# A change to a kernel

A Trainium2 kernel in raw Bass. Each change is traced through the code before it is run; then its result is given, and at the end why.

## The inputs

From the reference program:

~~~python
D_MODEL = 1024
BATCH = 1
SEQ = 512
DEPTH = 1
HEAD_DIM = 64
LRU_WIDTH = D_MODEL // 2
LRU_BLOCKS = 8
LRU_BLOCK_DIM = LRU_WIDTH // LRU_BLOCKS
CONV_WIDTH = 4
LRU_C = 8.0
NSA_HEADS = D_MODEL // 128
NSA_KV_HEADS = 2
NSA_GROUP = NSA_HEADS // NSA_KV_HEADS
NSA_WIDTH = NSA_HEADS * HEAD_DIM
NSA_KV_WIDTH = NSA_KV_HEADS * HEAD_DIM
CMP_LEN = 32
CMP_STRIDE = 16
SLC_LEN = 64
N_SELECT = 16
WINDOW = 512
SLC_Q_CHUNK = 32
FOX_HEADS = D_MODEL // 128
FOX_WIDTH = FOX_HEADS * HEAD_DIM
Q_BLOCK = 128
D_MIX = LRU_WIDTH + NSA_WIDTH + FOX_WIDTH
IN_SPLITS = (LRU_WIDTH, LRU_WIDTH,
             NSA_WIDTH, NSA_KV_WIDTH, NSA_KV_WIDTH, NSA_KV_WIDTH, NSA_KV_WIDTH, NSA_KV_WIDTH, NSA_KV_WIDTH,
             3 * NSA_HEADS, NSA_WIDTH,
             FOX_WIDTH, FOX_WIDTH, FOX_WIDTH, FOX_HEADS, FOX_WIDTH)
D_IN = sum(IN_SPLITS)
IN_OFFSETS = tuple(int(o) for o in np.cumsum(IN_SPLITS)[:-1])
NORM_EPS = 1e-6
NEG_INF = -1e30
FORCE_SCORE = 1e9
def setup_inputs(seed: int = 0) -> dict:
    key = jax.random.key(seed)
    ks = jax.random.split(key, 22)
    f32 = jnp.float32
    def nrm(k, shape, scale):
        return jax.random.normal(k, shape, f32) * scale
    L = DEPTH
    a0 = jax.random.uniform(ks[10], (L, LRU_WIDTH), f32, 0.9, 0.999)
    return {
        'x': nrm(ks[0], (BATCH, SEQ, D_MODEL), 1.0),
        'norm_g': 1.0 + nrm(ks[1], (L, D_MODEL), 0.1),
        'w_in': nrm(ks[2], (L, D_MODEL, D_IN), D_MODEL ** -0.5),
        'w_out': nrm(ks[3], (L, D_MIX, D_MODEL), D_MIX ** -0.5),
        'conv_w': nrm(ks[4], (L, CONV_WIDTH, LRU_WIDTH), CONV_WIDTH ** -0.5),
        'conv_b': nrm(ks[5], (L, LRU_WIDTH), 0.02),
        'lru_wa': nrm(ks[6], (L, LRU_BLOCKS, LRU_BLOCK_DIM, LRU_BLOCK_DIM), LRU_BLOCK_DIM ** -0.5),
        'lru_ba': nrm(ks[7], (L, LRU_WIDTH), 0.1),
        'lru_wx': nrm(ks[8], (L, LRU_BLOCKS, LRU_BLOCK_DIM, LRU_BLOCK_DIM), LRU_BLOCK_DIM ** -0.5),
        'lru_bx': nrm(ks[9], (L, LRU_WIDTH), 0.1),
        'lru_lambda': jnp.log(a0) - jnp.log1p(-a0),
        'nsa_q_g': 1.0 + nrm(ks[11], (L, HEAD_DIM), 0.1),
        'nsa_k_g': 1.0 + nrm(ks[12], (L, 3, HEAD_DIM), 0.1),
        'cmp_pe_k': nrm(ks[13], (L, CMP_LEN, HEAD_DIM), 0.1),
        'cmp_pe_v': nrm(ks[14], (L, CMP_LEN, HEAD_DIM), 0.1),
        'cmp_wk': nrm(ks[15], (L, CMP_LEN, HEAD_DIM, HEAD_DIM), (CMP_LEN * HEAD_DIM) ** -0.5),
        'cmp_wv': nrm(ks[16], (L, CMP_LEN, HEAD_DIM, HEAD_DIM), (CMP_LEN * HEAD_DIM) ** -0.5),
        'nsa_gate_b': nrm(ks[17], (L, 3 * NSA_HEADS), 0.1),
        'fox_q_g': 1.0 + nrm(ks[18], (L, HEAD_DIM), 0.1),
        'fox_k_g': 1.0 + nrm(ks[19], (L, HEAD_DIM), 0.1),
        'fox_f_b': 2.0 + nrm(ks[20], (L, FOX_HEADS), 0.5),
    }
def setup_inputs(seed=0):
    import zlib
    import numpy as np
    out = dict(_drawn_inputs(seed))
    spreads = {}
    factors = {'conv_b': 3.551,
     'lru_ba': 8.0,
     'lru_bx': 8.0,
     'nsa_q_g': 8.0,
     'nsa_k_g': 8.0,
     'cmp_pe_k': 8.0,
     'cmp_pe_v': 3.499,
     'nsa_gate_b': 8.0,
     'fox_q_g': 5.491,
     'fox_k_g': 5.369}
    for name, (base, spread) in spreads.items():
        noise = np.random.default_rng([zlib.crc32(name.encode()), seed]).standard_normal(out[name].shape)
        drawn = base * np.exp(spread * noise) if base else spread * noise
        out[name] = jnp.asarray(drawn.astype(out[name].dtype))
    for name, factor in factors.items():
        out[name] = (out[name] * factor).astype(out[name].dtype)
    return out
~~~

## The kernel

This version passes the check below. Parts that the changes do not touch are left out, as marked.

~~~python
from contextlib import ExitStack
import numpy as np
import concourse.bass as bass
from concourse import mybir
F32 = mybir.dt.float32
F32R = mybir.dt.float32r
BF16 = mybir.dt.bfloat16
ACT = mybir.ActivationFunctionType
ALU = mybir.AluOpType
AX = mybir.AxisListType
P = 128
SEQ, D = 512, 1024
HD = 64
KT = D // P
NT = SEQ // P
LRU_T = 512 // P
HEADS = 8
KVH = 2
GROUP = HEADS // KVH
CMP_LEN, CMP_STRIDE = 32, 16
N_CMP = (SEQ - CMP_LEN) // CMP_STRIDE + 1
CMP_PAD = 32
CONV = 4
D_MIX = 1536
# ... lines 25 to 39 stand in the diff
AHEAD = 3
T_LAG, V_LAG = 5, 7
VISITS = {0: (0,), 3: tuple(range(1, NT))}
TILES = (1, 2, 0, 0, 3, 1, 2, 3)
S_RING, P_RING, M_RING, R_RING = 4, 6, 8, 4
# ... lines 45 to 47 left out
COLS = {"u": 0, "zl": 512, "nq": 1024, "kc": 1536, "vc": 1664, "ks": 1792, "vs": 1920, "kw": 2048, "vw": 2176,
        "gl": 2304, "zn": 2328, "fq": 2840, "fk": 3352, "vf": 3864, "fl": 4376, "zf": 4384}
CH = {}
# ... lines 51 to 57 stand in the diff
IDENT, BLOCK, CAUSAL, CMPMASK, CONST_W = 0, P, 2 * P, 3 * P, 3 * P + NT * CMP_PAD
FIRST_Z = AT["zn", 0]
TAIL_AT = (AT["vc", 0], AT["vc", 0], AT["ks", 0], AT["ks", 0], AT["kw", 0], AT["nq", 0], AT["vn", 0], AT["vn", 0])
# ... lines 61 to 65 left out
def program(nc, xT, x_tok, w_in, w_out, chan, const, lru_w, cmp_w, out):
    ctx = ExitStack()
    with ctx:
        def sem(name):
            return ctx.enter_context(nc.semaphore(name))
        def sb(name, shape, dt=F32, where=ctx):
            return where.enter_context(nc.sbuf_tensor(name, shape, dt))
        raw = sb("raw", [P, RAW, D])
        wh = sb("wh", [P, HL, D], F32R)
        wl = sb("wl", [P, HL, D], F32R)
        cst = sb("cst", [P, CONST_W])
        chn = sb("chn", [P, CH_W])
        ident, block_mean = (cst[:, o:o + P] for o in (IDENT, BLOCK))
# ... lines 79 to 82 left out
        log_f = head_sel_f[96:96 + HEADS, :].bitcast(F32)
        c_parts = sb("c_parts", [96, SEQ], BF16)
# ... lines 85 to 91 stand in the diff
        work = sb("work", [P, SEQ])
        eps1 = sb("eps1", [P, 1])
        eps64 = sb("eps64", [P, 1])
        one1 = sb("one1", [P, 1])
        half_eps = sb("half_eps", [P, 2])
        csp = sb("csp", [P, 2, LRU_T])
        negmax = sb("negmax", [P, M_RING])
# ... lines 99 to 108 stand in the diff
        v_cmp = sb("v_cmp", [HD, KVH, CMP_PAD])
        v_blocks = sb("v_blocks", [P, KVH, GROUP * HD])
        cmp_stat = sb("cmp_stat", [P, 3, HEADS])
        with ExitStack() as v:
            xh = sb("xh", [P, KT, SEQ], F32R, v)
            xl = sb("xl", [P, KT, SEQ], F32R, v)
            with ExitStack() as m:
# ... lines 116 to 122 left out
                with ExitStack() as w:
                    x_raw = sb("x_raw", [P, KT, SEQ], F32, w)
                with ExitStack() as w:
                    u_pad = sb("u_pad", [P, LRU_T, SEQ + CONV - 1], F32, w)
                    xc = sb("xc", [P, LRU_T, SEQ], F32, w)
# ... lines 128 to 133 stand in the diff
                    probs = sb("probs", [P, P_RING - 2, SEQ], F32, w)
                    pT = sb("pT", [P, 2, 2, PT_W], F32, w)
# ... lines 136 to 145 left out
        bank = [ctx.enter_context(nc.psum_tensor(f"bank{i}", [P, SEQ], F32)) for i in range(8)]
        PROJ = (bank[6], bank[0], bank[1])
        AUX_A, AUX_B, MEAN = bank[2], bank[3], bank[4]
        NORM_W = bank[5]
        SCORE = (bank[4], bank[5], bank[6], bank[0])
        PT = (bank[7], bank[1])
        PTB = len(PT)
        OUT = (bank[2], bank[3])
# ... lines 154 to 156 left out
        raw_loaded = [sem(f"raw_loaded{i}") for i in range(RAW)]
        wh_ready, wl_ready, w_used = sem("wh_ready"), sem("wl_ready"), sem("w_used")
# ... lines 159 to 162 left out
        small_consts = sem("small_consts")
        proj_done, proj_read = sem("proj_done"), sem("proj_read")
        conv_first, conv_done = sem("conv_first"), sem("conv_done")
        lru_gates, lru_sig, lru_tau = sem("lru_gates"), sem("lru_sig"), sem("lru_tau")
        lam_act, csp_ready = sem("lam_act"), sem("csp_ready")
        zl_sig, zl_done, sel_ready = sem("zl_sig"), sem("zl_done"), sem("sel_ready")
# ... lines 169 to 175 stand in the diff
        k_cmp_n, k_cmp_hr, k_cmp_ready = sem("k_cmp_n"), sem("k_cmp_hr"), sem("k_cmp_ready")
        v_cmp_T, v_cmp_ready = sem("v_cmp_T"), sem("v_cmp_ready")
        sq_ready, norm_mean, norm_seed = sem("sq_ready"), sem("norm_mean"), sem("norm_seed")
        normed, h_ready, l_ready, stacked = sem("normed"), sem("h_ready"), sem("l_ready"), sem("stacked")
        cmp_s, cmp_shift, cmp_exp, cmp_p = sem("cmp_s"), sem("cmp_shift"), sem("cmp_exp"), sem("cmp_p")
        cmp_pT, cmp_pT_sb, cmp_o, cmp_o_read = sem("cmp_pT"), sem("cmp_pT_sb"), sem("cmp_o"), sem("cmp_o_read")
# ... lines 182 to 187 left out
        out_sum, out_ready, res_loaded, stored = sem("out_sum"), sem("out_ready"), sem("res_loaded"), sem("stored")
        def chain(eng, name):
            s, n = sem(name), [0]
            def link(ins):
                n[0] += 1
                ins.then_inc(s, 1)
# ... lines 194 to 200 stand in the diff
        def wait_bank(eng, unit):
            if unit >= len(PROJ):
                eng.wait_ge(proj_read, unit - len(PROJ) + 1)
# ... lines 204 to 231 left out
        PAIR_UNITS = 2 * NT
        NSA_UNITS, UNITS = HEADS * PAIR_UNITS, len(pairs) * PAIR_UNITS
# ... lines 234 to 271 left out
        def wait_pT(eng, u):
            if copied_by_act(u):
                eng.wait_ge(pT_act, sum(copied_by_act(x) for x in range(u + 1)))
            else:
                eng.wait_ge(pT_dve, sum(not copied_by_act(x) for x in range(u + 1)))
# ... lines 277 to 280 left out
        def probs_of(u, a, b):
            slot = u % P_RING
# ... lines 283 to 294 left out
        def _(sp):
            def load_w(c):
                if c >= N_STREAM:
# ... lines 298 to 305 stand in the diff
                sp.wait_ge(l_ready, n + 1)
                for s in range(2):
                    own, other = half_of(s), half_of(1 - s)
                    for plane in key_planes(c, s):
                        sp.dma_start(plane[other, :].bitcast(F32), plane[own, :].bitcast(F32)).then_inc(stacked, 16)
# ... lines 311 to 345 left out
            for n, t in enumerate(OUT_ORDER):
                for half in range(2):
                    cols = slice(half * 512, (half + 1) * 512)
# ... lines 349 to 352 left out
        def _(pool):
# ... lines 354 to 364 left out
            for k in POOL_SQUARES:
                pool.wait_ge(x_loaded[k], 16)
                nc.gpsimd.tensor_tensor(pool_square(k), x_raw[:, k, :], x_raw[:, k, :], ALU.mult).then_inc(x_sq_pool, 1)
            def scale_probs(first, last):
                for u in range(first, last):
                    group, h, b, t = unit(u)
# ... lines 371 to 377 stand in the diff
            for c in range(N_STREAM):
                if c == NSA_END + AHEAD:
                    pool.wait_ge(gates_ready, 1)
                    scale_probs(0, NSA_UNITS)
# ... lines 382 to 388 left out
                if 0 <= j < LRU_T:
                    pool.wait_ge(lru_sqrt, j + 1)
                    pool.wait_ge(lru_ix, j + 1)
                    nc.gpsimd.tensor_tensor(ig[:, j, :], ig[:, j, :], u_pad[:, j, 0:SEQ],
                                            ALU.mult).then_inc(lru_ixs, 1)
# ... lines 394 to 405 stand in the diff
                big = scale != 1.0
                link(act.activation(y, x, ACT.Ln, bias=(eps64 if big else eps1)[0:rows, :], scale=scale))
                link(act.activation(y, y, ACT.Exp, scale=-0.5))
                act.activation(y2, y, ACT.Square)
                return act.activation(w, x, ACT.Identity, bias=half_eps[0:rows, int(big):int(big) + 1],
                                      scale=-0.5 * scale)
            def before(c):
                kind, j = CHUNKS[c]
                if kind == "u":
                    act.wait_ge(proj_read, proj_units(c) + 1)
                    act.activation(xc[:, j, :], u_pad[:, j, 0:SEQ], ACT.Identity, bias=ch("conv_b", j),
                                   scale=ch("conv_w", j)).then_inc(conv_first, 1)
# ... lines 418 to 428 left out
            def after(c):
                kind, j = CHUNKS[c]
                if kind == "u":
# ... lines 432 to 434 left out
                    act.activation(tau[:, j, :], AUX_A[:, :], ACT.Sigmoid, bias=ch("ba", j)).then_inc(lru_sig, 1)
                    act.activation(ig[:, j, :], AUX_B[:, :], ACT.Sigmoid, bias=ch("bx", j)).then_inc(lru_sig, 1)
# ... lines 437 to 447 stand in the diff
                    n = nth_normed(c)
                    act.wait_ge(norm_mean, n + 1)
                    eighth = kind in ("nq", "fq")
# ... lines 451 to 454 left out
            def norm_high(c):
                kind, j = CHUNKS[c]
                if c in NORMED:
                    n = nth_normed(c)
                    act.wait_ge(normed, n + 1)
                    if kind == "fq" and j == 0:
                        act.wait_ge(s_ready, NSA_UNITS)
                    for s in range(2):
                        high, _ = operand_parts(c, s)
# ... lines 464 to 470 stand in the diff
                    if t == 0:
                        act.wait_ge(proj_read, unit)
# ... lines 473 to 480 stand in the diff
                if 1 <= i < 4:
                    act.wait_ge(y_ready, i)
                if i == 4:
                    act.wait_ge(av_done, NT * len(pairs))
                act.activation(z_gated(i), z_raw(i), ACT.Sigmoid).then_inc(z_sig, 1)
            def older_high(i):
                for e in older_outputs(i):
                    dst, src = output_tile(e)
# ... lines 489 to 521 left out
            for k in range(KT):
                act.wait_ge(x_loaded[k], 16)
                act.activation(xh[:, k, :], x_raw[:, k, :], ACT.Copy, scale=ch("norm_g", k)).then_inc(xh_ready, 1)
                if k == KT // 2:
                    split(0)
            split(1)
            act.wait_ge(x_sq_used, KT)
# ... lines 529 to 534 stand in the diff
                    act.wait_ge(cmp_shift, t + 1)
# ... lines 536 to 543 stand in the diff
                    norm_high(c - 1)
                read_tokens(c, MIDDLE, NT)
                if c == AT["kc", 0]:
                    act.wait_ge(lru_tau, LRU_T)
                    act.wait_ge(conv_done, LRU_T)
# ... lines 549 to 556 stand in the diff
                        act.activation(xc[:, j, :], xc[:, j, :], ACT.Exp, scale=-1.0).then_inc(lru_seed, 1)
                if c == AT["nq", 0]:
                    act.wait_ge(cmp_evac, 1)
                    act.activation(k_cmp_sq[:, :, :], k_cmp[:, :, :], ACT.Square).then_inc(cmp_sq, 1)
# ... lines 561 to 570 left out
            for c in range(NSA_END, FOX_END):
                norm_seeds(c - 1)
                split(c + AHEAD)
                before(c)
                read_tokens(c, 0, MIDDLE)
                norm_high(c - 1)
                read_tokens(c, MIDDLE, NT)
                if CHUNKS[c][0] == "zn":
                    z_gate(c)
            act.preload_act_table_set("natural_log_exp_and_others")
            attention(NSA_UNITS, UNITS)
            act.wait_ge(s_ready, UNITS)
            act.wait_ge(y_ready, 4)
            for c in range(FOX_END, N_IN):
# ... lines 585 to 594 left out
        def _(dve):
            link = chain(lambda: dve, "dve_chain")
            def ch(name, j=0):
                return chn[:, CH[name] + j:CH[name] + j + 1]
# ... lines 599 to 616 stand in the diff
                    if i == 0:
                        dve.wait_ge(l_ready, len(NORMED))
                    elif 2 <= i < 4:
                        dve.wait_ge(y_ready, i - 1)
                    elif i == 4:
                        dve.wait_ge(pT_ready, UNITS)
                else:
                    n = nth_normed(c)
# ... lines 625 to 631 stand in the diff
                    return
# ... lines 633 to 643 left out
            def split_low(c):
# ... lines 645 to 651 stand in the diff
                dve.tensor_tensor(y_lru[:, j, :], y_lru[:, j, :], sq[:, :], ALU.mult).then_inc(zl_done, 1)
                dve.wait_ge(zl_done, j + 1)
                dve.wait_ge(lru_h, j + 1)
                link(dve.tensor_tensor(y_lru[:, j, :], y_lru[:, j, :], u_pad[:, j, 0:SEQ], ALU.mult))
            def after(c):
                kind, j = CHUNKS[c]
                if c in NORMED:
# ... lines 659 to 662 left out
                    dve.scalar_tensor_tensor(qr[:, n % 2, :], qr[:, n % 2, :], ch(GAIN[kind]), std[:, :], ALU.mult,
                                             ALU.mult).then_inc(normed, 1)
                    for s in range(2):
                        high, low = operand_parts(c, s)
# ... lines 667 to 681 stand in the diff
                link(dve.tensor_copy(c_parts[0:HEADS, :], b))
                link(dve.tensor_tensor(b, b, c_parts[0:HEADS, :], ALU.subtract))
                link(dve.tensor_copy(mid, b))
# ... lines 685 to 694 stand in the diff
                    dve.wait_ge(lru_seed, j + 1)
                    dve.wait_ge(lru_ixs, j + 1)
                    link(dve.scalar_tensor_tensor(h, t, 1.0, d, ALU.add, ALU.mult))
                    link(dve.scalar_tensor_tensor(d, h, 2.0, d, ALU.subtract, ALU.mult))
# ... lines 699 to 713 left out
            def cmp_out(i):
                dve.wait_ge(cmp_prod, i + 1)
                dve.wait_ge(small_consts, 1)
                src = (AUX_A if i == 0 else AUX_B)[0:HD, 0:KVH * CMP_PAD].rearrange("p (g n) -> p g n", g=KVH)
# ... lines 718 to 734 left out
            def cmp_probs(t):
# ... lines 736 to 738 left out
                mx, sm, rc = (cmp_stat[:, i, :] for i in range(3))
# ... lines 740 to 749 left out
                dve.tensor_tensor(p3, p3, mx.unsqueeze(2).broadcast_to([P, HEADS, CMP_PAD]),
                                  ALU.subtract).then_inc(cmp_shift, 1)
# ... lines 752 to 762 stand in the diff
                dve.wait_ge(cmp_pT, t + 1)
# ... lines 764 to 767 left out
                dve.tensor_copy(std[:, 0:2 * P], PT[0][:, 0:2 * P]).then_inc(cmp_pT_sb, 1)
# ... lines 769 to 782 left out
            def older_low(i):
                for e in older_outputs(i):
                    dst, src = output_tile(e)
# ... lines 786 to 862 left out
            dve.tensor_scalar(csp[:, 0, :], csp[:, 0, :], 4.0, None, ALU.mult).then_inc(csp_ready, 1)
            dve.wait_ge(x_sq_used, KT)
# ... lines 865 to 867 left out
            dve.reciprocal(rstd_bc[:, :], rstd_bc[:, :]).then_inc(rstd_ready, 1)
# ... lines 869 to 884 stand in the diff
                    cmp_out(0)
                    pair_pe(1)
                if c == AT["nq", 2]:
# ... lines 888 to 895 left out
                if c == AT["nq", 3]:
# ... lines 897 to 903 stand in the diff
                after(c - 1)
# ... lines 905 to 925 left out
            for n, t in enumerate(OUT_ORDER):
                for half in range(2):
                    dve.wait_ge(out_sum, 2 * n + half + 1)
                    cols = slice(half * 512, (half + 1) * 512)
                    dve.tensor_tensor(y_out[:, t, cols], bank[2 * t + half][:, :], x_res[:, t, cols],
                                      ALU.add).then_inc(out_ready, 1)
        @block.tensor
        def _(pe):
            def project(c):
# ... lines 935 to 949 stand in the diff
                            pe.matmul(dst, xh[:, k, toks], lo[:, k], start=False, stop=False)
                            mm = pe.matmul(dst, xl[:, k, toks], hi[:, k], start=False, stop=(k == KT - 1))
                        mm.then_inc(proj_done, 1)
                        if t == 0:
                            head_mean(c - 1)
                    return
# ... lines 956 to 963 stand in the diff
                    if k == KT // 2 and c == AT["zl", 0]:
# ... lines 965 to 971 stand in the diff
                mm.then_inc(proj_done, 1)
# ... lines 973 to 987 left out
            def compress(i):
                pe.wait_ge(kv_pe_ready, i + 1)
                pe.wait_ge(cmp_w_loaded, 16)
                dst = (AUX_A if i == 0 else AUX_B)[0:HD, 0:KVH * CMP_PAD].rearrange("p (g n) -> p g n", g=KVH)
                for j in range(CMP_LEN // 2):
                    part = j // 8
                    mm = pe.matmul(dst[:, :, 0:N_CMP], cmp_w_sb[:, i, j, :],
# ... lines 995 to 1017 left out
            def cmp_values(t):
# ... lines 1019 to 1023 left out
                for i in range(HEADS // 2):
                    g, r = divmod(i, GROUP // 2)
                    mm = pe.matmul(OUT[t % 2][:, i * P:(i + 1) * P], v_blocks[:, g, r * P:(r + 1) * P],
                                   std[:, g * P:(g + 1) * P], start=True, stop=True)
                mm.then_inc(cmp_o, 1)
            def unit_scores(u):
                group, h, _, t = unit(u)
# ... lines 1031 to 1040 left out
                dst, q = SCORE[u % S_RING], q[:, t * P:(t + 1) * P]
                if group == "fox":
                    pe.matmul(dst[:, 0:n], head_sel[:, h, :], c_parts[:, 0:n], start=True, stop=False)
                pe.matmul(dst[:, 0:n], q, kh[:, 0:n], start=(group == "nsa"), stop=False)
                pe.matmul(dst[:, 0:n], q, kl[:, 0:n], start=False, stop=True).then_inc(s_ready, 1)
            def unit_transpose(u):
# ... lines 1047 to 1052 stand in the diff
                mm.then_inc(pT_ready, 1)
            def pair_values(w, tiles):
                group, i, b = pairs[w]
# ... lines 1056 to 1064 left out
                for j in tiles:
                    for side in range(2):
                        weights = pT[:, w % 2, side, 0:NT * KEYS].rearrange("p (t k) -> p t k", t=NT)
                        moving = weights[:, j:NT, j * P:(j + 1) * P] if j < NT - 1 else pT[:, w % 2, side, PT_W - P:PT_W]
                        mm = pe.matmul(OUT[o % 2][half_of(side), j * P:SEQ], values_of(w, side)[:, j, :], moving,
# ... lines 1070 to 1085 left out
            for k in range(KT):
# ... lines 1087 to 1093 left out
                pe.matmul(MEAN[:, :], ones, square, start=(k == 0),
                          stop=(k == KT - 1)).then_inc(x_sq_used, 1)
            for c in range(NSA_END):
# ... lines 1097 to 1116 stand in the diff
                    compress(1)
                    pe.wait_ge(cmp_sq, 1)
                    pe.matmul(AUX_A[0:HD, 0:KVH * CMP_PAD], block_mean[0:HD, 0:HD],
                              k_cmp_sq[:, :, :].rearrange("p g n -> p (g n)"), start=True, stop=True)\
                        .then_inc(cmp_mean, 1)
                if c == AT["nq", 3]:
                    pe.wait_ge(cmp_evac, 2)
# ... lines 1124 to 1129 stand in the diff
                    if t < NT - 1:
                        cmp_scores(t + 1)
                        cmp_values(t)
            attention(0, NSA_UNITS)
            for c in range(NSA_END, FOX_END):
                if c == NSA_END + 2:
                    wait_pT(pe, NSA_UNITS - 1)
                if c > NSA_END:
                    project(c)
            pe.wait_ge(l_ready, len(NORMED))
            pe.wait_ge(stacked, 16 * stack_copies(len(NORMED)))
            pe.wait_ge(normed, len(NORMED))
            pe.wait_ge(c_ready, 1)
            attention(NSA_UNITS, UNITS)
            for c in range(FOX_END, N_IN):
# ... lines 1145 to 1148 left out
            for e in range(ET):
# ... lines 1150 to 1152 left out
                for n, t in enumerate(OUT_ORDER):
# ... lines 1154 to 1160 left out
                    for half in range(2):
                        dst = bank[2 * t + half][:, :]
                        cols = slice(half * 512, (half + 1) * 512)
                        pe.matmul(dst, yh[:, e, toks], wh[:, c % HL, cols], start=(e == 0), stop=False)
                        pe.matmul(dst, yh[:, e, toks], wl[:, c % HL, cols], start=False, stop=False)
                        mm = pe.matmul(dst, yl[:, e, toks], wh[:, c % HL, cols], start=False, stop=(e == ET - 1))
                        if e == ET - 1:
                            mm.then_inc(out_sum, 1)
                if e < ET - 1:
                    mm.then_inc(w_used, 1)
def pack(x, norm_g, w_in, w_out, conv_w, conv_b, lru_wa, lru_ba, lru_wx, lru_bx, lru_lambda, nsa_q_g, nsa_k_g,
         cmp_pe_k, cmp_pe_v, cmp_wk, cmp_wv, nsa_gate_b, fox_q_g, fox_k_g, fox_f_b):
    f = np.float32
# ... lines 1174 to 1185 stand in the diff
        a = np.asarray(a)
        chan[0:a.shape[0], CH[name]:CH[name] + a.shape[1]] = a
    put("norm_g", norm_g[0].reshape(KT, P).T)
    put("conv_w", conv_w[0].reshape(CONV * LRU_T, P).T)
    for name, a in (("conv_b", conv_b), ("ba", lru_ba), ("bx", lru_bx), ("lam", lru_lambda)):
        put(name, a[0].reshape(LRU_T, P).T)
# ... lines 1192 to 1199 stand in the diff
    for i, a in enumerate((lru_wa[0], lru_wx[0])):
        for b in range(2 * LRU_T):
            r = (b % 2) * HD
# ... lines 1203 to 1236 left out
~~~

## The check

Each version is built for the chip and then run in the instruction-level simulator with its race detector on. The run must end, and the outputs must be finite and agree with the reference within bounds. A version can fail by a data race, a semaphore race, a deadlock, NaN or inf, wrong values, a read of memory that it has not written, or a refusal by the build. The simulator fills memory that was never written with NaN and refuses most reads of bytes that still belong to an earlier tile. The race detector takes semaphore waits and drains, with what follows from them, as order. Queue order serves between TensorE's matmuls and transposes, except in the row-tile case below; on another engine it does not order a compute instruction's write after an earlier compute instruction's read, whatever the distance. It also counts as data races, when nothing orders them, two engines on one PSUM bank and 32-partition quadrant, reads included; two matmuls from different row tiles of one tiling mode into one bank and quadrant; and two Pool instructions in which different Q7 cores both read or both write the same 16 partitions, the cores being counted from each operand's start partition. A wait on an engine's compute instruction covers its earlier compute instructions. Most reads of SBUF or PSUM bytes last written under another tensor's name are refused, padding included.

## Change 1, to the kernel above

~~~diff
--- before.py
+++ after.py
@@ -25,15 +25,18 @@
 ET = D_MIX // P
 EPS = 1e-6
 NEG = -1e30
-CHUNKS = ([("u", j) for j in range(4)] + [("fg", 0), ("kc", 0), ("vc", 0), ("ks", 0), ("kw", 0)]
-          + [("nq", j) for j in range(4)] + [("vn", 0), ("vn", 1)] + [("zl", j) for j in range(4)]
+CHUNKS = ([("u", j) for j in range(4)] + [("kc", 0), ("vc", 0), ("ks", 0), ("kw", 0)]
+          + [("nq", j) for j in range(4)] + [("vn", j) for j in range(3)] + [("zl", j) for j in range(4)]
           + [("fq", j) for j in range(4)] + [("fk", 0), ("vf", 0), ("vf", 1)] + [("fk", j) for j in range(1, 4)]
           + [("vf", 2), ("vf", 3)] + [("zn", j) for j in range(4)] + [("zf", j) for j in range(4)])
 N_IN = len(CHUNKS)
 N_STREAM = N_IN + ET
 AT = {x: c for c, x in enumerate(CHUNKS)}
 NORMED = [c for c, (kind, _) in enumerate(CHUNKS) if kind in ("ks", "kw", "nq", "fq", "fk")]
-TOKEN_MAJOR = ("vn", "vf")
+TOKEN_MAJOR = {"vn": 3, "vf": 2}
+FG_W = HEADS + 3 * HEADS
+VN_W = 2 * KVH * HD + FG_W
+VN_P = VN_W // TOKEN_MAJOR["vn"]
 NSA_END = AT["zl", 3] + 1
 FOX_END = AT["zn", 3] + 1
 RAW, HL = 3, 4
@@ -51,7 +54,7 @@
 _at = 0
 for _n, _w in (("norm_g", KT), ("conv_w", CONV * LRU_T), ("conv_b", LRU_T), ("ba", LRU_T), ("bx", LRU_T),
                ("lam", LRU_T), ("nq_g", 1), ("kcmp_g", 1), ("ks_g", 1), ("kw_g", 1), ("fq_g", 1), ("fk_g", 1),
-               ("fg_b", 1), ("pe_k", CMP_LEN // 2), ("pe_v", CMP_LEN // 2)):
+               ("fg_b", FG_W), ("pe_k", CMP_LEN // 2), ("pe_v", CMP_LEN // 2)):
     CH[_n] = _at
     _at += _w
 CH_W = _at
@@ -85,7 +88,7 @@
         rstd_bc = sb("rstd_bc", [P, SEQ])
         rstd_col = sb("rstd_col", [P, NT])
         y_lru = sb("y_lru", [P, LRU_T, SEQ])
-        gates = sb("gates", [P, NT, 3 * HEADS])
+        gates = sb("gates", [P, NT, FG_W])
         qr = sb("qr", [P, 2, SEQ])
         sq = sb("sq", [P, SEQ])
         std = sb("std", [P, SEQ])
@@ -99,10 +102,8 @@
         rsum = sb("rsum", [P, R_RING, 2])
         rcp = sb("rcp", [P, R_RING, 2])
         k_cmp = sb("k_cmp", [HD, KVH, CMP_PAD])
-        k_cmp_sq = sb("k_cmp_sq", [HD, KVH, CMP_PAD])
-        k_cmp_y = sb("k_cmp_y", [HD, KVH, CMP_PAD])
-        k_cmp_w = sb("k_cmp_w", [HD, KVH, CMP_PAD])
-        v_nsa = sb("v_nsa", [P, NT, 2 * KVH * HD])
+        v_nsa = sb("v_nsa", [P, NT, VN_W])
+        fg = v_nsa[:, :, VN_W - FG_W:]
         o_nsa = sb("o_nsa", [P, HEADS // 2, SEQ])
         k_cmp_parts = sb("k_cmp_parts", [P, KVH, 2, CMP_PAD], F32R)
         k_cmp_h, k_cmp_l = k_cmp_parts[:, :, 0, :], k_cmp_parts[:, :, 1, :]
@@ -128,6 +129,9 @@
                     tau = sb("tau", [P, LRU_T, SEQ], F32, w)
                     ig = sb("ig", [P, LRU_T, SEQ], F32, w)
                     lru_w_sb = sb("lru_w_sb", [P, 2, LRU_T, P], F32, w)
+                    k_cmp_sq = sb("k_cmp_sq", [HD, KVH, CMP_PAD], F32, w)
+                    k_cmp_y = sb("k_cmp_y", [HD, KVH, CMP_PAD], F32, w)
+                    k_cmp_w = sb("k_cmp_w", [HD, KVH, CMP_PAD], F32, w)
                 with ExitStack() as w:
                     v_fox = sb("v_fox", [P, NT, HEADS * HD], F32, w)
                     o_fox = sb("o_fox", [P, HEADS // 2, SEQ], F32, w)
@@ -169,7 +173,8 @@
         ones_ready = sem("ones_ready")
         lru_sqrt, lru_seed = sem("lru_sqrt"), sem("lru_seed")
         lru_ix, lru_ixs, lru_h = sem("lru_ix"), sem("lru_ixs"), sem("lru_h")
-        fg_act, gates_T, gates_ready, c_ready = sem("fg_act"), sem("gates_T"), sem("gates_ready"), sem("c_ready")
+        fg_sum, fg_act, gates_ready = sem("fg_sum"), sem("fg_act"), sem("gates_ready")
+        log_ready, log_T, log_placed, c_ready = sem("log_ready"), sem("log_T"), sem("log_placed"), sem("c_ready")
         kv_shifted = [sem("kv_shifted_k"), sem("kv_shifted_v")]
         kv_pe_ready, cmp_prod = sem("kv_pe_ready"), sem("cmp_prod")
         cmp_evac, cmp_sq, cmp_mean, cmp_std = sem("cmp_evac"), sem("cmp_sq"), sem("cmp_mean"), sem("cmp_std")
@@ -194,7 +199,9 @@
                 eng().wait_ge(s, n[0])
             return link
         def proj_units(c):
-            return sum(1 if k not in TOKEN_MAJOR else NT if j % 2 == 0 else 0 for k, j in CHUNKS[:c])
+            return sum(1 if k not in TOKEN_MAJOR else NT if j % TOKEN_MAJOR[k] == 0 else 0 for k, j in CHUNKS[:c])
+        def width(c):
+            return KT * VN_P if c < N_IN and CHUNKS[c][0] == "vn" else D
         def proj_bank(unit):
             first = max(proj_units(c) for c in (0, NSA_END, FOX_END) if proj_units(c) <= unit)
             return PROJ[(unit - first) % len(PROJ)]
@@ -298,8 +305,8 @@
                     return
                 if c >= RAW:
                     sp.wait_ge(wl_ready, c - RAW + 1)
-                src = w_in[c] if c < N_IN else w_out[c - N_IN]
-                sp.dma_start(raw[:, c % RAW, :], src).then_inc(raw_loaded[c % RAW], 16)
+                src = (w_in[c] if c < N_IN else w_out[c - N_IN])[:, 0:width(c)]
+                sp.dma_start(raw[:, c % RAW, 0:width(c)], src).then_inc(raw_loaded[c % RAW], 16)
             def stack(c):
                 n = nth_normed(c)
                 sp.wait_ge(h_ready, 2 * n + 2)
@@ -371,7 +378,7 @@
                     q, n = u // 2, (t + 1) * P
                     pool.wait_ge(rcp_ready, q + 1)
                     p = probs_of(u, 0, n)
-                    gate = gates[:, t, 3 * h + b:3 * h + b + 1] if group == "nsa" else one1[:, :]
+                    gate = gates[:, t, HEADS + 3 * h + b:HEADS + 3 * h + b + 1] if group == "nsa" else one1[:, :]
                     nc.gpsimd.tensor_scalar(p, p, rcp[:, q % R_RING, u % 2:u % 2 + 1], gate,
                                             ALU.mult, ALU.mult).then_inc(p_scaled, 1)
             pool.wait_ge(small_consts, 1)
@@ -394,12 +401,15 @@
         @block.scalar
         def _(act):
             link = chain(lambda: act, "act_chain")
+            def split_ahead(c):
+                if c + AHEAD != AT["vn", 2]:
+                    split(c + AHEAD)
             def split(c):
                 if c >= N_STREAM:
                     return
                 act.wait_ge(raw_loaded[c % RAW], 16 * (c // RAW + 1))
                 wait_slot(act, c)
-                act.activation(wh[:, c % HL, :], raw[:, c % RAW, :], ACT.Copy).then_inc(wh_ready, 1)
+                act.activation(wh[:, c % HL, 0:width(c)], raw[:, c % RAW, 0:width(c)], ACT.Copy).then_inc(wh_ready, 1)
             def ch(name, j=0):
                 return chn[:, CH[name] + j:CH[name] + j + 1]
             def rsqrt_seed(x, scale, y, y2, w, rows=P):
@@ -437,11 +447,6 @@
                     act.wait_ge(lru_sig, 2 * j + 2)
                     act.activation(tau[:, j, :], tau[:, j, :], ACT.Tanh,
                                    scale=csp[:, 0, j:j + 1]).then_inc(lru_tau, 1)
-                if kind == "fg":
-                    act.wait_ge(proj_read, proj_units(c) + 1)
-                    b = ch("fg_b")
-                    act.activation(std[0:64, :], qr[0:64, 0, :], ACT.Sigmoid, bias=b[0:64]).then_inc(fg_act, 1)
-                    link(act.activation(sq[0:HEADS, :], qr[0:HEADS, 0, :], ACT.Abs, bias=b[0:HEADS]))
             def norm_seeds(c):
                 kind = CHUNKS[c][0]
                 if c in NORMED:
@@ -464,7 +469,7 @@
                         act.activation(high, qr[half_of(s), n % 2, :], ACT.Copy).then_inc(h_ready, 1)
             def read_tokens(c, first, last):
                 kind, j = CHUNKS[c]
-                if kind not in TOKEN_MAJOR or j % 2:
+                if kind not in TOKEN_MAJOR or j % TOKEN_MAJOR[kind]:
                     return
                 for t in range(first, last):
                     unit = proj_units(c) + t
@@ -473,8 +478,21 @@
                         act.wait_ge(rcol_ready, 1)
                     act.wait_ge(proj_done, unit + 1)
                     dst = v_nsa[:, t, :] if kind == "vn" else v_fox[:, t, j * P:(j + 2) * P]
-                    act.activation(dst, proj_bank(unit)[:, 0:2 * P], ACT.Copy,
+                    act.activation(dst, proj_bank(unit)[:, 0:VN_W if kind == "vn" else 2 * P], ACT.Copy,
                                    scale=rstd_col[:, t:t + 1]).then_inc(proj_read, 1)
+            def gate_exps():
+                act.wait_ge(fg_sum, 1)
+                act.activation(gates[:, :, HEADS:], fg[:, :, HEADS:], ACT.Exp, scale=-1.0).then_inc(fg_act, 1)
+                act.activation(gates[:, :, 0:HEADS], fg[:, :, 0:HEADS], ACT.Abs).then_inc(fg_act, 1)
+                act.wait_ge(fg_act, 2)
+                link(act.activation(gates[:, :, 0:HEADS], gates[:, :, 0:HEADS], ACT.Exp, scale=-1.0))
+                act.activation(gates[:, :, 0:HEADS], gates[:, :, 0:HEADS], ACT.Ln, bias=one1[:, :]).then_inc(fg_act, 1)
+            def place_log():
+                act.wait_ge(log_T, 1)
+                act.wait_ge(sel_ready, 1)
+                for t in range(NT):
+                    act.activation(log_f[:, t * P:(t + 1) * P], PT[0][t * FG_W:t * FG_W + HEADS, SEQ - P:],
+                                   ACT.Copy).then_inc(log_placed, 1)
             def z_gate(c):
                 i = c - FIRST_Z
                 act.wait_ge(proj_read, proj_units(c) + 1)
@@ -529,6 +547,10 @@
             act.activation(rstd_bc[:, :], MEAN[:, :], ACT.Sqrt, bias=eps1[:, :], scale=1.0 / D).then_inc(std_ready, 1)
             split(2)
             for c in range(NSA_END):
+                if c == AT["zl", 0]:
+                    gate_exps()
+                if c == AT["zl", 2]:
+                    place_log()
                 if CHUNKS[c][0] == "zl":
                     t = CHUNKS[c][1]
                     p = qr[:, t % 2, 0:HEADS * CMP_PAD]
@@ -536,8 +558,10 @@
                     act.activation(p, p, ACT.Exp).then_inc(cmp_exp, 1)
                 if c >= 1:
                     norm_seeds(c - 1)
-                split(c + AHEAD)
+                split_ahead(c)
                 before(c)
+                if c + AHEAD == AT["vn", 1]:
+                    split(AT["vn", 2])
                 read_tokens(c, 0, MIDDLE)
                 if c >= 1:
                     after(c - 1)
@@ -549,8 +573,6 @@
                     for j in range(LRU_T):
                         act.activation(u_pad[:, j, 0:SEQ], tau[:, j, :], ACT.Sqrt, scale=4.0).then_inc(lru_sqrt, 1)
                     act.preload_act_table_set("natural_log_exp_and_others")
-                    link(act.activation(sq[0:HEADS, :], sq[0:HEADS, :], ACT.Exp, scale=-1.0))
-                    act.activation(sq[0:HEADS, :], sq[0:HEADS, :], ACT.Ln, bias=one1[0:HEADS, :]).then_inc(fg_act, 1)
                     for j in range(LRU_T):
                         act.wait_ge(lru_ix, j + 1)
                         link(act.activation(xc[:, j, :], tau[:, j, :], ACT.Ln, bias=one1[:, :]))
@@ -599,18 +621,15 @@
             def evac(c):
                 kind, j = CHUNKS[c]
                 unit = proj_units(c)
-                if CHUNKS[c - 1][0] in TOKEN_MAJOR:
+                if c >= 1 and CHUNKS[c - 1][0] in TOKEN_MAJOR:
                     dve.wait_ge(proj_read, unit)
                 dve.wait_ge(proj_done, unit + 1)
-                rows = 64 if kind == "fg" else P
                 if kind == "u":
                     dst = u_pad[:, j, CONV - 1:]
                 elif kind == "zl":
                     dst = y_lru[:, j, :]
                 elif kind in ("kc", "vc"):
                     dst = kv_cm[:, 0 if kind == "kc" else 1, :]
-                elif kind == "fg":
-                    dst = qr[0:64, 0, :]
                 elif kind in ("zn", "zf"):
                     i = c - FIRST_Z
                     dst = z_raw(i)
@@ -625,7 +644,7 @@
                     dst = qr[:, n % 2, :]
                     if n >= 2:
                         dve.wait_ge(l_ready, n - 1)
-                dve.tensor_tensor(dst, proj_bank(unit)[0:rows, :], rstd_bc[0:rows, :], ALU.mult).then_inc(proj_read, 1)
+                dve.tensor_tensor(dst, proj_bank(unit)[:, :], rstd_bc[:, :], ALU.mult).then_inc(proj_read, 1)
             def before(c):
                 kind, j = CHUNKS[c]
                 if kind in TOKEN_MAJOR:
@@ -645,7 +664,8 @@
                 if c >= N_STREAM:
                     return
                 dve.wait_ge(wh_ready, c + 1)
-                dve.tensor_tensor(wl[:, c % HL, :], raw[:, c % RAW, :], wh[:, c % HL, :].bitcast(F32),
+                cols = slice(0, width(c))
+                dve.tensor_tensor(wl[:, c % HL, cols], raw[:, c % RAW, cols], wh[:, c % HL, cols].bitcast(F32),
                                   ALU.subtract).then_inc(wl_ready, 1)
             def lru_output(j):
                 dve.wait_ge(zl_sig, j + 1)
@@ -667,15 +687,25 @@
                         dve.wait_ge(h_ready, 2 * n + s + 1)
                         ins = dve.tensor_tensor(low, qr[half_of(s), n % 2, :], high.bitcast(F32), ALU.subtract)
                     ins.then_inc(l_ready, 1)
+            def gate_sums():
+                dve.wait_ge(proj_read, proj_units(AT["vn", 2]))
+                bias = chn[:, CH["fg_b"]:CH["fg_b"] + FG_W].unsqueeze(1).broadcast_to([P, NT, FG_W])
+                dve.tensor_tensor(fg[:, :, :], fg, bias, ALU.add).then_inc(fg_sum, 1)
+            def branch_gates():
+                dve.wait_ge(fg_act, 1)
+                link(dve.tensor_scalar(gates[:, :, HEADS:], gates[:, :, HEADS:], 1.0, None, ALU.add))
+                dve.reciprocal(gates[:, :, HEADS:], gates[:, :, HEADS:]).then_inc(gates_ready, 1)
+                dve.wait_ge(gates_ready, 1)
             def log_sigmoid():
-                f = qr[0:HEADS, 0, :]
-                dve.wait_ge(fg_act, 2)
-                link(dve.tensor_scalar(f, f, ch("fg_b")[0:HEADS], 0.0, ALU.add, ALU.min))
-                link(dve.tensor_tensor(log_f, f, sq[0:HEADS, :], ALU.subtract))
+                f = fg[:, :, 0:HEADS]
+                dve.wait_ge(fg_act, 3)
+                link(dve.tensor_scalar(f, f, 0.0, None, ALU.min))
+                dve.tensor_tensor(gates[:, :, 0:HEADS], f, gates[:, :, 0:HEADS], ALU.subtract).then_inc(log_ready, 1)
             def forget_gates():
                 one, b = std[96:96 + HEADS, :], work[0:HEADS, :]
                 mid = std[0:HEADS, :].bitcast(BF16)[:, 0:SEQ]
                 dve.wait_ge(normed, len(NORMED))
+                dve.wait_ge(log_placed, NT)
                 link(dve.memset(one, 1.0))
                 link(dve.tensor_tensor_scan(b, one, log_f, 0.0, ALU.mult, ALU.subtract))
                 dve.wait_ge(small_consts, 1)
@@ -685,10 +715,6 @@
                 link(dve.tensor_tensor(b, b, mid, ALU.subtract))
                 dve.tensor_copy(c_parts[32:32 + HEADS, :], mid)
                 dve.tensor_copy(c_parts[64:64 + HEADS, :], b).then_inc(c_ready, 1)
-            def branch_gates():
-                dve.wait_ge(gates_T, 1)
-                dve.tensor_copy(gates[:, :, :], AUX_A[:, 0:NT * 64].rearrange("p (t c) -> p t c", t=NT)
-                                [:, :, 32:32 + 3 * HEADS]).then_inc(gates_ready, 1)
             def lru_tail(j, half):
                 t, h, g, d = tau[:, j, :], u_pad[:, j, 0:SEQ], ig[:, j, :], xc[:, j, :]
                 if half == 0:
@@ -752,11 +778,13 @@
                 if t >= 1:
                     cmp_out_read(t - 1)
                     lru_output(t - 1)
+                if t == 0:
+                    branch_gates()
                 dve.wait_ge(cmp_exp, t + 1)
                 link(dve.tensor_reduce(sm, p3, AX.X, ALU.add))
                 link(dve.tensor_scalar(sm, sm, 1e-30, None, ALU.max))
                 link(dve.reciprocal(rc, sm))
-                link(dve.tensor_tensor(rc, rc, gates[:, t, 0:3 * HEADS:3], ALU.mult))
+                link(dve.tensor_tensor(rc, rc, gates[:, t, HEADS::3], ALU.mult))
                 dve.tensor_tensor(p3, p3, rc.unsqueeze(2).broadcast_to([P, HEADS, CMP_PAD]),
                                   ALU.mult).then_inc(cmp_p, 1)
             def cmp_transposed(t):
@@ -869,16 +897,17 @@
             dve.wait_ge(rstd_ready, 1)
             split_low(2)
             for c in range(NSA_END):
+                if c == AT["zl", 0]:
+                    gate_sums()
                 if CHUNKS[c][0] == "zl":
                     cmp_probs(CHUNKS[c][1])
                 before(c)
-                if c == AT["kc", 0]:
+                if c == AT["zl", 0]:
+                    log_sigmoid()
+                if c == AT["vc", 0]:
                     dve.wait_ge(rstd_T, 1)
                     dve.tensor_copy(rstd_col[:, :], AUX_B[:, :].rearrange("p (t c) -> p t c", t=NT)[:, :, 0])\
                        .then_inc(rcol_ready, 1)
-                if c == AT["vc", 0]:
-                    branch_gates()
-                    log_sigmoid()
                 if c == AT["ks", 0]:
                     pair_pe(0)
                 if c == AT["nq", 0]:
@@ -897,7 +926,10 @@
                     cmp_norm()
                 if CHUNKS[c][0] == "zl":
                     cmp_transposed(CHUNKS[c][1])
-                split_low(c + AHEAD)
+                if c + AHEAD != AT["vn", 2]:
+                    split_low(c + AHEAD)
+                if c + AHEAD == AT["vn", 1]:
+                    split_low(AT["vn", 2])
             attention(0, NSA_UNITS)
             for c in range(NSA_END, FOX_END):
                 before(c)
@@ -935,15 +967,15 @@
                 kind, j = CHUNKS[c]
                 slot = c % HL
                 if kind in TOKEN_MAJOR:
-                    if j % 2:
+                    n = TOKEN_MAJOR[kind]
+                    if j % n:
                         return
-                    pe.wait_ge(wl_ready, c + 2)
-                    hi = wh[:, slot:slot + 2, :].rearrange("p s (k c) -> p k s c", k=KT)
-                    lo = wl[:, slot:slot + 2, :].rearrange("p s (k c) -> p k s c", k=KT)
+                    pe.wait_ge(wl_ready, c + n)
+                    hi, lo = (w[:, slot:slot + n, 0:width(c)].rearrange("p s (k c) -> p k s c", k=KT) for w in (wh, wl))
                     for t in range(NT):
                         unit = proj_units(c) + t
                         wait_bank(pe, unit)
-                        dst = proj_bank(unit)[:, 0:2 * P].rearrange("p (s c) -> p s c", s=2)
+                        dst = proj_bank(unit)[:, 0:n * width(c) // KT].rearrange("p (s c) -> p s c", s=n)
                         toks = slice(t * P, (t + 1) * P)
                         for k in range(KT):
                             pe.matmul(dst, xh[:, k, toks], hi[:, k], start=(k == 0), stop=False)
@@ -956,8 +988,7 @@
                 unit = proj_units(c)
                 wait_bank(pe, unit)
                 pe.wait_ge(wl_ready, c + 1)
-                m = 64 if kind == "fg" else P
-                dst = proj_bank(unit)[0:m, :]
+                dst = proj_bank(unit)[:, :]
                 for k in range(KT):
                     if k == KT // 2 + 1 and c - 1 in NORMED:
                         head_mean(c - 1)
@@ -965,7 +996,7 @@
                         cmp_scores(0)
                     if c == 0:
                         pe.wait_ge(xl_ready, k + 1)
-                    hi, lo = wh[:, slot, k * P:k * P + m], wl[:, slot, k * P:k * P + m]
+                    hi, lo = wh[:, slot, k * P:(k + 1) * P], wl[:, slot, k * P:(k + 1) * P]
                     pe.matmul(dst, hi, xh[:, k, :], start=(k == 0), stop=False)
                     pe.matmul(dst, hi, xl[:, k, :], start=False, stop=False)
                     mm = pe.matmul(dst, lo, xh[:, k, :], start=False, stop=(k == KT - 1))
@@ -1047,6 +1078,8 @@
                 pe.wait_ge(p_scaled, u + 1)
                 if u >= PTB:
                     wait_pT(pe, u - PTB)
+                elif u == 0:
+                    pe.wait_ge(log_placed, NT)
                 for j in range(unit(u)[3] + 1):
                     cols = slice(j * P, (j + 1) * P)
                     mm = pe.transpose(PT[u % PTB][:, cols], probs_of(u, j * P, (j + 1) * P), ident)
@@ -1097,20 +1130,14 @@
                 project(c)
                 if c >= 1 and CHUNKS[c - 1][0] == "u":
                     gates_of(CHUNKS[c - 1][1])
-                if c == AT["kc", 0]:
+                if c == AT["vc", 0]:
                     pe.wait_ge(rstd_ready, 1)
                     pe.wait_ge(const_loaded, 16)
                     pe.wait_ge(lru_sig, 2 * LRU_T)
                     for t in range(NT):
                         mm = pe.transpose(AUX_B[:, t * P:(t + 1) * P], rstd_bc[:, t * P:(t + 1) * P], ident)
                     mm.then_inc(rstd_T, 1)
-                if c == AT["vc", 0]:
-                    pe.wait_ge(fg_act, 1)
-                    for t in range(NT):
-                        mm = pe.transpose(AUX_A[:, t * 64:(t + 1) * 64], std[0:64, t * P:(t + 1) * P], ident[0:64, 0:64])
-                    mm.then_inc(gates_T, 1)
                 if c == AT["kw", 0]:
-                    pe.wait_ge(gates_ready, 1)
                     compress(0)
                 if c == AT["nq", 1]:
                     pe.wait_ge(rcol_ready, 1)
@@ -1124,6 +1151,10 @@
                     for g in range(KVH):
                         mm = pe.transpose(AUX_B[0:CMP_PAD, g * HD:(g + 1) * HD], v_cmp[:, g, :], ident[0:HD, 0:HD])
                     mm.then_inc(v_cmp_T, 1)
+                if c == AT["zl", 1]:
+                    pe.wait_ge(log_ready, 1)
+                    pe.transpose(PT[0][:, SEQ - P:], gates[:, :, :].rearrange("p t c -> p (t c)"),
+                                 ident).then_inc(log_T, 1)
                 if CHUNKS[c][0] == "zl":
                     t = CHUNKS[c][1]
                     cmp_transpose(t)
@@ -1174,12 +1205,13 @@
     w = w_in[0]
     chunks = np.zeros((N_IN, P, KT, P), f)
     for c, (kind, j) in enumerate(CHUNKS):
-        if kind == "fg":
-            chunks[c, :, :, 0:HEADS] = w[:, COLS["fl"]:COLS["fl"] + HEADS].reshape(KT, P, -1).transpose(1, 0, 2)
-            chunks[c, :, :, 32:32 + 3 * HEADS] = (
-                w[:, COLS["gl"]:COLS["gl"] + 3 * HEADS].reshape(KT, P, -1).transpose(1, 0, 2))
+        if kind == "vn":
+            cols = np.concatenate([w[:, COLS[x]:COLS[x] + n]
+                                   for x, n in (("vs", P), ("vw", P), ("fl", HEADS), ("gl", 3 * HEADS))], axis=1)
+            cols = cols[:, j * VN_P:(j + 1) * VN_P].reshape(KT, P, VN_P).transpose(1, 0, 2)
+            chunks[c].reshape(P, D)[:, 0:KT * VN_P] = cols.reshape(P, KT * VN_P)
             continue
-        o = COLS[("vs", "vw")[j]] if kind == "vn" else COLS[kind] + j * P
+        o = COLS[kind] + j * P
         chunks[c] = w[:, o:o + P].reshape(KT, P, P).transpose(1, 0, 2)
     chan = np.zeros((P, CH_W), f)
     def put(name, a):
@@ -1192,8 +1224,7 @@
     for name, a in (("nq_g", nsa_q_g[0]), ("kcmp_g", nsa_k_g[0, 0]), ("ks_g", nsa_k_g[0, 1]), ("kw_g", nsa_k_g[0, 2]),
                     ("fq_g", fox_q_g[0]), ("fk_g", fox_k_g[0])):
         put(name, np.concatenate([a, a])[:, None])
-    chan[0:HEADS, CH["fg_b"]] = fox_f_b[0]
-    chan[32:32 + 3 * HEADS, CH["fg_b"]] = nsa_gate_b[0]
+    put("fg_b", np.tile(np.concatenate([fox_f_b[0], nsa_gate_b[0]]), (P, 1)))
     for name, a in (("pe_k", cmp_pe_k), ("pe_v", cmp_pe_v)):
         put(name, a[0].reshape(CMP_LEN // 2, 2, HD).transpose(1, 2, 0).reshape(P, CMP_LEN // 2))
     lru = np.zeros((P, 2, LRU_T, P), f)
~~~

### Trace

1. The hunks, in order.
- Constants: `fg` leaves CHUNKS and `vn` gets three parts. FG_W = 32, VN_W = 288, VN_P = 96.
- `fg_b` becomes 32 columns; `gates` becomes [P, 4, 32].
- `v_nsa` becomes [P, 4, 288] with the view `fg`. `k_cmp_sq/y/w` move into the LRU scope.
- New semaphores: fg_sum, log_ready, log_T, log_placed.
- `proj_units` counts by `TOKEN_MAJOR[k]`; `width`, `load_w`, `split` and `split_low` use 768 columns for `vn`.
- Pool gate index: `HEADS + 3*h + b`.
- ACT: `split_ahead`, `gate_exps` (zl0), `place_log` (zl2), wider `read_tokens`.
- DVE: `evac` loses its `fg` case; `gate_sums`, `branch_gates` and `log_sigmoid` are at zl0; rstd_T moves to vc.
- PE: three-slot `vn`, rstd transpose at vc, log transpose into PT[0] (bank7) at zl1, log_placed wait at transpose 0.
- Pack: columns and biases follow the new layout.

2. Chunk numbers: u 0-3, kc 4, vc 5, ks 6, kw 7, nq 8-11, vn 12-14, zl 15-18, fq 19-22. NSA_END is 19 as before. `vn` takes slots 0, 1, 2 of HL = 4, and `slot:slot + n` is contiguous. vf at 24, 25 and at 29, 30 keeps slots 0, 1 and 1, 2. Output per token tile is 3*96 = 288 fp32, inside one 512-column bank. The pack writes `(KT, P, VN_P).transpose(1,0,2)` into 768 columns, which matches `"p s (k c) -> p k s c"`. Values close.

3. Can the extra split deadlock? ACT c=9 splits 12; c=10 splits 13, then 14 after `before(10)`; c=11 skips; c=12 splits 15. DVE goes 12, 13+14, none, 15, so the counts wh_ready and wl_ready stay in chunk order. Chunk 14 reuses slot 2 from chunk 10, whose projection needs wl_ready 11 and chunk 9's norm inputs, among others. Its raw slot needs wl_ready 12, from DVE c=8. The SP loop that interleaves loads with `stack` is left out, so its order cannot be traced. The printed lines show no cycle.

4. Projection counts: proj_units(12) = 12, vn units are 12-15, proj_units(14) = 16. `gate_sums` waits proj_read 16, which covers all four ACT copies. zl0 is unit 16 and its `evac` waits proj_read 16. The bias add is in place on v_nsa[:, :, 256:288], columns the ACT copies wrote under that name.

5. Gate arithmetic. ACT: Exp(-x) on columns 8-31 (fg_act 1), Abs on 0-7 (fg_act 2), then Exp and Ln (fg_act 3). DVE after 1: add 1 and reciprocal, giving a sigmoid. DVE after 3: min(x, 0) minus Ln(1 + exp(-|x|)), giving log sigmoid. `gates[:, t, HEADS::3]` picks 8, 11, ..., 29, eight entries. fg_act comes from ACT alone, whose queue the Trainium skill (PSUM page) calls strict FIFO, so wait 1 is met by the first. Pool's wait on gates_ready 1 follows the reciprocal. Closed.

6. Space: v_nsa +512 bytes, gates +128, fg_b +124, three k_cmp buffers -768 from the permanent area. The total is level; the LRU scope gains 768. The k_cmp buffers serve nq iterations, before attention uses the other scope. Small.

7. The log transpose. PE at c=16 (zl1) runs project(16), `pe.wait_ge(log_ready, 1)`, then `pe.transpose(PT[0][:, SEQ - P:], ...)` with log_T. gates is 4*32 = 128 columns, so rows t*32..t*32+7 hold tile t's logs, which is what `place_log` addresses. Is bank7 free then? DVE's earlier read of PT[0] is cmp_pT_sb 1, on which `cmp_values(0)` depends; its own wait lines are left out, though it reads the `std` made by that copy. All 128 columns of gates were written before log_ready. This side closes.

8. What follows in bank7? Still at c=16, PE goes on to `cmp_transpose(1)`, which fills PT[0][:, 0:256]. DVE then waits `cmp_pT` 2 and runs `dve.tensor_copy(std[:, 0:2 * P], PT[0][:, 0:2 * P])`. Both touch bank7, in all four quadrants for the copy.

9. When does ACT read? At the top of ACT c=17: `place_log` waits `log_T` 1 and `sel_ready` 1, then reads PT[0][0:8], [32:40], [64:72], [96:104], columns 384-511: bank7, all four quadrants. Does an order exist against step 8? log_T 1 is incremented before cmp_transpose(1) in PE order, so it does not cover it.

10. Could an earlier ACT wait cover it? In ACT c=16 the exp waits cmp_shift 2, posted in DVE cmp_probs(1), ahead of `cmp_transposed(1)`. A wait on zl1's evacuation (proj_read 18) also precedes `cmp_transposed(1)`, since DVE runs `before(16)` first. split(19) depends on chunk 15's projection and on wl_ready 17. None reaches cmp_pT 2 or cmp_pT_sb 2. cmp_shift 3, which would follow DVE's copy, is waited on at c=17 only after `place_log`: the call stands above the `if CHUNKS[c][0] == "zl"` block.

11. Is there order the other way? cmp_transpose(1) needs the scaled probabilities cmp_p 2, which needs cmp_exp 2 from ACT c=16, an iteration before `place_log`. So it can run before, during or after the ACT reads. cmp_transpose(2) is different: cmp_p 3 needs cmp_exp 3, after `place_log`, so it is ordered. Only t = 1 is open. The left-out ACT lines of `before` and `after` for zl would have to wait on the compressed transpose, and nothing printed suggests it.

12. The columns differ (0-255 against 384-511), but the Trainium skill (PSUM page) says any two engines on one bank and quadrant collide, disjoint columns and reads against reads included. The PE write and the DVE copy for t = 1 are thus each a conflict with the four ACT copies.

13. Bank rotation. zl3 was unit 20, 20 % 3 = 2, bank1. It is now unit 19, 19 % 3 = 1, bank0, which is SCORE[3]. DVE's zl3 evacuation follows cmp_probs(3), while PE needs only that for cmp_transpose(3) before score units 0-3. Whether unit 3 waits on proj_read is in left-out lines, so this stays a possible second conflict. The new wait on log_placed 4 at transpose 0 protects bank7 from the attention transposes only.

14. Remaining: forget_gates waits log_placed 4 before the scan reads log_f. ACT writes partitions 96-103 from PSUM starts 0, 32, 64, 96, fp32, all quadrant starts. rstd_T at vc follows lru_sig 8, which ACT gives in its iteration 4; rcol_ready comes before the vn reads. These close.

15. Weighing: arithmetic, counts and layout hold. The missing order between `place_log` and the t = 1 use of bank7 is met first and does not depend on timing for a detector that works from waits. The bank0 reuse is second. The forecast is a PSUM bank conflict reported as a data race.

Verdict before the run: it fails with a data race (chance of passing: 17 in 100).

### Result

The version failed with a data race.

~~~text
PsumBankConflict: PSUM bank conflict (core 0): Activation READ(bank7) and the earlier PE WRITE(bank7) both use PSUM bank 7, partitions 0-31, and nothing orders them: the earlier instruction is PE instruction #518 and engine Activation is only synchronized with PE instructions through #516.
Prior Instruction I-3408 :  PE Matmult out=[dt.float32@bank7_set+128:[[512, 128], [1, 128]]] in=[dt.float32@cst_set:[[512, 128], [1, 128]], dt.float32@qr_set+640:[[1024, 128], [1, 128]]] start_tensor_calc=True stop_tensor_calc=True is_transpose=True tile_size=(128, 128) tile_position=(0, 0)  update:S[cmp_pT]++1
Current Instruction I-723 : ACT Activation wait:S[sel_ready]>=1 out=[dt.float32@head_sel_f_set+49152:[[512, 8], [1, 128]]] in=[dt.float32@bank7_set+384:[[512, 8], [1, 128]], 0, 1, 0] func=ActivationFunctionType.Copy  update:S[log_placed]++1
~~~

## Trying a fix

Steps 9 to 11 found it: Activation I-723 is the first `place_log` copy from bank7+384, and PE I-3408 (#518, `cmp_pT`) is `cmp_transpose(1)`, beyond covered #516. The copies belong between `cmp_shift` 3 and `cmp_exp` 3. Step 13's bank0 reuse likewise gets a `proj_read` wait.

~~~diff
--- before.py
+++ after.py
@@ -550,10 +550,10 @@
                 if c == AT["zl", 0]:
                     gate_exps()
-                if c == AT["zl", 2]:
-                    place_log()
                 if CHUNKS[c][0] == "zl":
                     t = CHUNKS[c][1]
                     p = qr[:, t % 2, 0:HEADS * CMP_PAD]
                     act.wait_ge(cmp_shift, t + 1)
+                    if t == 2:
+                        place_log()
                     act.activation(p, p, ACT.Exp).then_inc(cmp_exp, 1)
                 if c >= 1:
@@ -1162,4 +1162,5 @@
                         cmp_scores(t + 1)
                         cmp_values(t)
+            pe.wait_ge(proj_read, proj_units(NSA_END))
             attention(0, NSA_UNITS)
             for c in range(NSA_END, FOX_END):
~~~

`cmp_shift` 3 follows DVE's t = 1 copy, hence `cmp_transpose(1)`; `cmp_exp` 3 follows the log copies, so `cmp_transpose(2)` comes later. `log_T` needs nothing from ACT's zl2 iteration, so no cycle appears. The PE wait asks for 20 reads, all of projections already issued, and covers zl3's read of bank0. The main risk is a further fault behind the first, in left-out attention or LRU lines. Chance of passing: 75 in 100.

The patched version passed the check.

The run confirms that the two waits together pass the check; it was not run on a chip. Moving `place_log` behind `cmp_shift` 3 cures the bank7 fault: its copies can no longer overlap the t = 1 transpose and copy. The `proj_read` wait before `attention` guesses at left-out lines, was not tested alone, and likely adds more order than needed. The `log_placed` wait at transpose 0 looks redundant in both versions: the copies precede `cmp_exp` 3 in each, and by step 11 `cmp_transpose(2)` depends on that.

## Why change 1 failed

The deciding rule is that two engines may not use one PSUM bank and quadrant without order, even at disjoint columns. It stands in the check and in the Trainium skill (PSUM). Before the change ACT did not read the logs from bank7: DVE wrote the logs straight into `log_f`, the gates were transposed into `AUX_A`, and `gates_ready` held back `compress(0)`.

A chip is exposed too: if the accesses overlap, the PSUM page gives `PSUM_COLLISION` and wrong data for the reader (not run).

The trace in hindsight. The forecast was right. Steps 8 to 11 decided it, and the message bears out step 10: no earlier ACT wait reaches `cmp_pT` 2. Step 13's doubt about zl3 in bank0 (unit 19, 19 % 3 = 1) rested on left-out lines. The failing run did not report it and the patched version adds a wait there, so no printed run settles whether it was a conflict. The pass does settle the split order of step 3, whose `stack` interleaving was left out. Step 7's free bank7 for the log transpose leaned on left-out waits of `cmp_values`; the patched version keeps that transpose where it was and passed. Step 11 leaned on unseen `before` and `after` lines of ACT; the message shows that they do not wait for `cmp_transpose(1)`.

To carry over. When a transpose borrows spare columns of a PSUM bank already in rotation, check that its reader is ordered against every access by another engine to that bank and quadrant, including writes the producer issues after its increment.
